# Weight look-ahead and the placement of residual stores and norm work in the seven-product projections

A Trainium2 kernel in Tile, reviewed for correctness before it was run.

## The reference

~~~python
import jax, jax.numpy as jnp
from jax import lax
import numpy as np
D_MODEL = 1024
BATCH = 1
SEQ = 512
DEPTH = 2
N_A = DEPTH // 2
N_B = DEPTH - N_A
N_HEADS = 16
HEAD_DIM = D_MODEL // N_HEADS
CONV_W = 3
D_FF = 2816
Q_BLOCK = 128
EPS = 1e-6
kernel_name = "yoco_shortconv_fox_hybrid"
def rmsnorm(x, g):
    xf = x.astype(jnp.float32)
    y = xf * lax.rsqrt(jnp.mean(xf * xf, axis=-1, keepdims=True) + EPS)
    return (y * g).astype(x.dtype)
def causal_dwconv(u, w):
    width = w.shape[0]
    s = u.shape[1]
    up = jnp.pad(u, ((0, 0), (width - 1, 0), (0, 0)))
    return sum(up[:, i:i + s] * w[i] for i in range(width))
def short_conv_mixer(xn, w_in, conv_w, w_out):
    proj = xn @ w_in
    b, c, h = jnp.split(proj, 3, axis=-1)
    u = causal_dwconv(c * h, conv_w)
    return (b * u) @ w_out
def conv_ffn(xn, w_up, conv_w, w_down):
    up = xn @ w_up
    a, g = jnp.split(up, 2, axis=-1)
    a = causal_dwconv(a, conv_w)
    return (jax.nn.silu(a) * g) @ w_down
def forgetting_attention(q, k, v, c):
    bsz, nh, s_len, hd = q.shape
    nb = s_len // Q_BLOCK
    scale = hd ** -0.5
    qb = q.reshape(bsz, nh, nb, Q_BLOCK, hd).transpose(2, 0, 1, 3, 4)
    cb = c.reshape(bsz, nh, nb, Q_BLOCK).transpose(2, 0, 1, 3)
    kpos = jnp.arange(s_len)
    def one_block(args):
        q_i, c_i, i = args
        s = jnp.einsum('bhqd,bhkd->bhqk', q_i, k, preferred_element_type=jnp.float32) * scale
        s = s + c_i[..., None] - c[:, :, None, :]
        qpos = i * Q_BLOCK + jnp.arange(Q_BLOCK)
        s = jnp.where(kpos[None, :] <= qpos[:, None], s, -jnp.inf)
        p = jax.nn.softmax(s, axis=-1)
        return jnp.einsum('bhqk,bhkd->bhqd', p.astype(v.dtype), v)
    o = lax.map(one_block, (qb, cb, jnp.arange(nb)))
    return o.transpose(1, 0, 3, 2, 4).reshape(bsz, s_len, nh * hd)
def setup_inputs(seed: int = 0) -> dict:
    key = jax.random.key(seed)
    ks = jax.random.split(key, 17)
    f32 = jnp.float32
    out_scale = (2 * DEPTH) ** -0.5
    def nrm(k, shape, scale):
        return jax.random.normal(k, shape, f32) * scale
    def gain(k, shape):
        return 1.0 + 0.02 * jax.random.normal(k, shape, f32)
    x = nrm(ks[0], (BATCH, SEQ, D_MODEL), 1.0)
    attn_norm = gain(ks[1], (DEPTH, D_MODEL))
    ffn_norm = gain(ks[2], (DEPTH, D_MODEL))
    a_w_in = nrm(ks[3], (N_A, D_MODEL, 3 * D_MODEL), D_MODEL ** -0.5)
    a_conv = nrm(ks[4], (N_A, CONV_W, D_MODEL), CONV_W ** -0.5)
    a_w_out = nrm(ks[5], (N_A, D_MODEL, D_MODEL), out_scale * D_MODEL ** -0.5)
    kv_norm = gain(ks[6], (D_MODEL,))
    w_kvf = jnp.concatenate([
        nrm(ks[7], (D_MODEL, 2 * D_MODEL), D_MODEL ** -0.5),
        nrm(ks[8], (D_MODEL, N_HEADS), 0.1 * D_MODEL ** -0.5),
    ], axis=1)
    b_f = jax.random.uniform(ks[9], (N_HEADS,), f32, 1.0, 6.0)
    k_norm = gain(ks[10], (HEAD_DIM,))
    b_w_qg = nrm(ks[11], (N_B, D_MODEL, 2 * D_MODEL), D_MODEL ** -0.5)
    q_norm = gain(ks[12], (N_B, HEAD_DIM))
    b_w_out = nrm(ks[13], (N_B, D_MODEL, D_MODEL), out_scale * D_MODEL ** -0.5)
    ffn_w_up = nrm(ks[14], (DEPTH, D_MODEL, 2 * D_FF), D_MODEL ** -0.5)
    ffn_conv = nrm(ks[15], (DEPTH, CONV_W, D_FF), CONV_W ** -0.5)
    ffn_w_down = nrm(ks[16], (DEPTH, D_FF, D_MODEL), out_scale * D_FF ** -0.5)
    return {"x": x, "attn_norm": attn_norm, "ffn_norm": ffn_norm,
            "a_w_in": a_w_in, "a_conv": a_conv, "a_w_out": a_w_out,
            "kv_norm": kv_norm, "w_kvf": w_kvf, "b_f": b_f, "k_norm": k_norm,
            "b_w_qg": b_w_qg, "q_norm": q_norm, "b_w_out": b_w_out,
            "ffn_w_up": ffn_w_up, "ffn_conv": ffn_conv, "ffn_w_down": ffn_w_down}
def reference(x, attn_norm, ffn_norm, a_w_in, a_conv, a_w_out, kv_norm, w_kvf, b_f,
              k_norm, b_w_qg, q_norm, b_w_out, ffn_w_up, ffn_conv, ffn_w_down):
    bsz, s_len, d = x.shape
    k = v = c = None
    for l in range(DEPTH):
        if l < N_A:
            xn = rmsnorm(x, attn_norm[l])
            x = x + short_conv_mixer(xn, a_w_in[l], a_conv[l], a_w_out[l])
        else:
            if l == N_A:
                h = rmsnorm(x, kv_norm)
                kvf = h @ w_kvf
                k_s = kvf[..., :d].reshape(bsz, s_len, N_HEADS, HEAD_DIM)
                v_s = kvf[..., d:2 * d].reshape(bsz, s_len, N_HEADS, HEAD_DIM)
                f_logit = (kvf[..., 2 * d:] + b_f).astype(jnp.float32)
                k = rmsnorm(k_s, k_norm).transpose(0, 2, 1, 3)
                v = v_s.transpose(0, 2, 1, 3)
                c = jnp.cumsum(jax.nn.log_sigmoid(f_logit), axis=1).transpose(0, 2, 1)
            j = l - N_A
            xn = rmsnorm(x, attn_norm[l])
            qg = xn @ b_w_qg[j]
            q = rmsnorm(qg[..., :d].reshape(bsz, s_len, N_HEADS, HEAD_DIM), q_norm[j])
            q = q.transpose(0, 2, 1, 3)
            o = forgetting_attention(q, k, v, c)
            o = o * jax.nn.sigmoid(qg[..., d:])
            x = x + o @ b_w_out[j]
        xn = rmsnorm(x, ffn_norm[l])
        x = x + conv_ffn(xn, ffn_w_up[l], ffn_conv[l], ffn_w_down[l])
    return x
_drawn_inputs = setup_inputs
def setup_inputs(seed=0):
    import zlib
    import numpy as np
    out = dict(_drawn_inputs(seed))
    spreads = {}
    factors = {'attn_norm': 3.323,
     'ffn_norm': 5.113,
     'kv_norm': 25.968,
     'k_norm': 24.21,
     'q_norm': 29.185}
    for name, (base, spread) in spreads.items():
        noise = np.random.default_rng([zlib.crc32(name.encode()), seed]).standard_normal(out[name].shape)
        drawn = base * np.exp(spread * noise) if base else spread * noise
        out[name] = __import__('jax').numpy.asarray(drawn.astype(out[name].dtype))
    for name, factor in factors.items():
        out[name] = (out[name] * factor).astype(out[name].dtype)
    return out
~~~

## The kernel before

This version passed the check below.

Parts that the change does not touch are left out, as marked.

~~~python
from contextlib import ExitStack, contextmanager
import concourse.bass as bass
import concourse.tile as tile
from concourse import mybir
from concourse._compat import with_exitstack
F32 = mybir.dt.float32
F32R = mybir.dt.float32r
BF16 = mybir.dt.bfloat16
AF = mybir.ActivationFunctionType
ALU = mybir.AluOpType
PSUM = bass.MemoryType.PSUM
DRAM = bass.MemoryType.DRAM
P = 128
T = 512
D = 1024
KT = D // P
HT = T // 2
H = 16
NP = H // 2
HD = 64
DFF = 2816
JT = DFF // P
NB = T // P
EPS = 1e-6
PG = {"mix": 0, "ffn0": 8, "kv": 16, "attn": 24, "ffn1": 32}
PC_A = 40
PC_F = (64, 64 + 66)
PC_QN = 196
PC_KN = 197
PC_BF = 198
NPAR = 208
C_ID = 0
C_MASK = 128
C_E = 256
C_ET = 384
NCST = 384 + 1024
@with_exitstack
def trunk(ctx: ExitStack, tc: tile.TileContext, x_t, a_in, a_out, up0, down0, wk, wv, wf, wqg, b_out,
          up1, down1, par, cst, out_t):
    nc = tc.nc
    const = ctx.enter_context(tc.tile_pool(name="const", bufs=1))
    misc = ctx.enter_context(tc.tile_pool(name="misc", bufs=8))
    small = ctx.enter_context(tc.tile_pool(name="small", bufs=3))
    normed_ = ctx.enter_context(tc.tile_pool(name="norm", bufs=16))
    banks = {n: ctx.enter_context(tc.tile_pool(name=n, bufs=b, space=PSUM))
             for n, b in (("mm", 2), ("st", 4), ("at", 2))}
    dram = ctx.enter_context(tc.tile_pool(name="dram", bufs=1, space=DRAM))
    pool = {}
    def stage(*sizes):
        pools = ExitStack()
        pool.clear()
        for name, bufs in sizes:
            pool[name] = pools.enter_context(tc.tile_pool(name=name, bufs=bufs))
        return pools
    count = [0]
    def new(pool, tag, shape, dtype, **kw):
        count[0] += 1
        return pool.tile(shape, dtype, tag=tag, name=f"{tag}_{count[0]}", **kw)
# ... lines 59 to 67 left out
        return new(pool["raw"], "raw", [P, 2 * T], F32)
    def S():
        return new(pool["sum"], "sum", [P, 2 * T], F32)
    turn = [0]
    def bank(name):
        return new(banks[name], name, [P, T], F32)
    def mmps():
        turn[0] += 1
        return bank(("mm", "mm", "st", "st", "st", "st")[turn[0] % 6])
    pr = const.tile([P, NPAR], F32, tag="pr", name="pr")
    cs = const.tile([P, C_ET], F32, tag="cs", name="cs")
    dense = (("raw", 4), ("sum", 4), ("g", 32), ("w", 12))
    pools = stage(*dense)
    x = [G() for _ in range(KT)]
    ones = const.tile([P, P], F32R, tag="ones", name="ones")
    nc.vector.memset(ones.bitcast(F32), 1.0)
    busy = G(F32R)
    nc.vector.memset(busy.bitcast(F32), 0.0)
    idle = bank("at")
    one1 = const.tile([P, 16], F32, tag="one1", name="one1")
    nc.vector.memset(one1, 1.0)
    ident = cs[:, C_ID:C_ID + P]
    def parts(raw, n):
        step = 2 * T if "w" in pool else T
        for c0 in range(0, n, step):
            c1 = min(n, c0 + step)
            if step > T:
                hi, lo = W(F32R), W(F32R)
            else:
                hi, lo = new(pool["whi"], "whi", [P, T], F32R), new(pool["wlo"], "wlo", [P, T], F32R)
            w = c1 - c0
            nc.scalar.copy(out=hi[:, :w], in_=raw[:, c0:c1])
            nc.vector.tensor_tensor(out=lo[:, :w], in0=raw[:, c0:c1], in1=hi[:, :w].bitcast(F32), op=ALU.subtract)
            yield from ((hi[:, c:c + P], lo[:, c:c + P]) for c in range(0, w, P))
    def weights(src):
        raw = R()
        nc.sync.dma_start(out=raw, in_=src)
        yield from parts(raw, D)
    def mac(ps, lh, rh, first, last):
        for h in range(2):
            f = slice(h * T // 2, (h + 1) * T // 2)
            go, end = first and h == 0, last and h == 1
            nc.tensor.matmul(ps[:, f], lhsT=lh[0], rhs=rh[0][:, f], start=go, stop=False, skip_group_check=True)
            nc.tensor.matmul(ps[:, f], lhsT=lh[0], rhs=rh[1][:, f], start=False, stop=False, skip_group_check=True)
            nc.tensor.matmul(ps[:, f], lhsT=lh[1], rhs=rh[0][:, f], start=False, stop=end, skip_group_check=True)
    class Line:
        def __init__(self, ahead, loads):
            self.units, self.loaded, self.ready = [], 0, 0
            self.cap, self.rawcap = ahead, loads
            self.pending = []
        def add(self, unit):
            unit.line, unit.at = self, len(self.units)
            self.units.append(unit)
            return unit
        def load_to(self, n):
            while self.loaded < min(n, len(self.units)):
                self.units[self.loaded].load()
                self.loaded += 1
        def use(self, unit, since=None):
            need, k = 0, (since or unit).at
            while k < len(self.units):
                need += self.units[k].size
                if need > self.cap and k > unit.at:
                    break
                k += 1
            self.load_to(k)
            while self.ready < k:
                self.pending.append(self.units[self.ready].prepare())
                next(self.pending[-1], None)
                self.ready += 1
            need, n = 0, self.ready
            while n < len(self.units):
                need += self.units[n].raws
                if need > self.rawcap:
                    break
                n += 1
            self.load_to(n)
        def step(self):
            for p in self.pending:
                next(p, None)
        def mid(self):
            for p in self.pending:
                for _ in p:
                    pass
            self.pending = []
    class One:
        size, raws = 2, 1
        def __init__(self, src):
            self.src = src
        def load(self):
            self.raw = R()
            nc.sync.dma_start(out=self.raw, in_=self.src)
        def prepare(self):
            self.w = list(parts(self.raw, D))
            yield
    def gemm(unit, xs):
        unit.line.use(unit)
        unit.line.mid()
        ps = mmps()
        for k, w in enumerate(unit.w):
            mac(ps, w, xs[k], k == 0, k == KT - 1)
        return ps
    def gemm2(units, xs, hold=1):
        for unit in units:
            unit.line.use(unit)
            unit.line.mid()
        pss = [mmps() for _ in units]
        for ks in (range(KT - hold), range(KT - hold, KT)):
            for unit, ps in zip(units, pss):
                for k in ks:
                    mac(ps, unit.w[k], xs[k], k == 0, k == KT - 1)
        return pss
    def split(src, hi=None, lo=None, eng=None):
        hi = hi if hi is not None else G(F32R)
        lo = lo if lo is not None else G(F32R)
        nc.scalar.copy(out=hi, in_=src)
        (eng or nc.vector).tensor_tensor(out=lo, in0=src, in1=hi.bitcast(F32), op=ALU.subtract)
        return hi, lo
    def scaled_split(src, gain, at=None):
        hi, lo = at or (G(F32R), G(F32R))
        chain["split"] = nc.scalar.activation(out=hi, in_=src, func=AF.Copy, scale=gain)
        chain["low"] = nc.vector.scalar_tensor_tensor(out=lo, in0=src, scalar=gain, in1=hi.bitcast(F32),
                                                      op0=ALU.mult, op1=ALU.subtract)
        return hi, lo
    chain = {}
    def ordered(ins, to):
        if to is not None:
            tc.add_manual_dep(ins.ins, to.ins.name,
                              mybir.DependencyInfo(mybir.DependencyClass.NoSync, mybir.DependencyReason.DATA),
                              reason="table set")
        return ins
    @contextmanager
    def in_order(*engines):
        traced = nc.cur_bb.bb.instructions
        n = len(traced)
        yield
        for eng in engines:
            own = [i for i in list(traced)[n:] if i.engine == eng.engine]
            for a, b in zip(own[:-1], own[1:]):
                tc.add_manual_dep(b, a.name, mybir.DependencyInfo(mybir.DependencyClass.NoSync,
# ... lines 208 to 222 left out
    class Norm:
# ... lines 224 to 233 left out
        def square(self, k, eng=None):
            sq = M()
            nc.scalar.activation(out=sq, in_=x[k], func=AF.Square)
            if self.acc is not None:
                (eng or nc.gpsimd).tensor_tensor(out=sq, in0=sq, in1=self.acc, op=ALU.add)
            self.acc = sq
        def finish(self):
            ps = bank("at")
            hi, lo = split(self.acc, M(F32R), M(F32R))
            nc.tensor.matmul(ps, lhsT=ones, rhs=hi, start=True, stop=False)
            nc.tensor.matmul(ps, lhsT=ones, rhs=lo, start=False, stop=True)
            v = new(const, "v1", [P, T], F32, bufs=1)
            r = new(const, "r", [P, T], F32, bufs=1)
# ... lines 247 to 270 left out
    class Seven:
# ... lines 272 to 275 left out
        def load(self):
            b = self.b
            self.raw = R(), R()
            for h, r in enumerate(self.raw):
                nc.sync.dma_start(out=r[:, 0:2 * b], in_=self.src[:, 2 * h * b:2 * (h + 1) * b])
        def prepare(self):
            b, (r0, r1) = self.b, self.raw
# ... lines 283 to 288 left out
            for names, raw in (("14", r0), ("75", s), ("63", s2), ("2", r1)):
                n = len(names) * b
                hi = W(F32R)
                lo = hi[:, n:2 * n] if len(names) == 1 else W(F32R)
                nc.scalar.copy(out=hi[:, 0:n], in_=raw[:, 0:n])
                nc.vector.tensor_tensor(out=lo[:, 0:n], in0=raw[:, 0:n], in1=hi[:, 0:n].bitcast(F32), op=ALU.subtract)
# ... lines 295 to 298 left out
        def go(self, names, xs, ks):
            l, r = slice(0, HT), slice(HT, T)
            for m in names:
                ps = {"1": self.b0[:, l], "2": self.b0[:, l], "5": self.b0[:, r], "3": self.b0[:, r],
                      "7": self.b1[:, r], "4": self.b1[:, r], "6": self.b1[:, l]}[m]
                for p in ks:
                    c = slice(p * P, (p + 1) * P)
                    wh, wl = (z[:, c] for z in self.w[m])
                    xh, xl = xs[p][m]
                    nc.tensor.matmul(ps, lhsT=wh, rhs=xh, start=m in "17" and p == 0, stop=False, skip_group_check=True)
                    nc.tensor.matmul(ps, lhsT=wh, rhs=xl, start=False, stop=False, skip_group_check=True)
                    nc.tensor.matmul(ps, lhsT=wl, rhs=xh, start=False, stop=p == self.n - 1, skip_group_check=True)
        def begin(self):
            self.b0, self.b1 = mmps(), mmps()
        def early(self, names, xs, ks):
            for m in names:
                self.go(m, xs, ks)
                if self.n - 1 in ks and m in "56":
                    s = M()
                    nc.scalar.copy(out=s, in_=self.b0 if m == "5" else self.b1)
                    if m == "5":
                        self.v = s
                    else:
                        self.s = s
        def sums(self):
            nc.vector.tensor_tensor(out=self.v, in0=self.v, in1=self.s, op=ALU.add)
            nc.gpsimd.tensor_tensor(out=self.v[:, HT:T], in0=self.v[:, 0:HT], in1=self.v[:, HT:T], op=ALU.add)
        def late(self, names, xs):
            self.go(names, xs, range(self.n))
    def added(sv, old, new_):
        l, r = slice(0, HT), slice(HT, T)
        (o0, o1), (x0, x1) = old, new_
        nc.gpsimd.tensor_tensor(out=o0[:, r], in0=o0[:, r], in1=sv.v[:, l], op=ALU.add)
        nc.vector.tensor_tensor(out=x1, in0=o1, in1=sv.v, op=ALU.subtract)
        nc.vector.tensor_tensor(out=x1[:, l], in0=x1[:, l], in1=sv.b1[:, r], op=ALU.subtract)
        return o0
    def conv(src, col):
        y = M()
        nc.scalar.activation(out=y, in_=src, func=AF.Copy, scale=pr[:, col + 2:col + 3])
        nc.vector.scalar_tensor_tensor(out=y[:, 1:T], in0=src[:, 0:T - 1], scalar=pr[:, col + 1:col + 2],
                                       in1=y[:, 1:T], op0=ALU.mult, op1=ALU.add)
        nc.vector.scalar_tensor_tensor(out=y[:, 2:T], in0=src[:, 0:T - 2], scalar=pr[:, col:col + 1],
                                       in1=y[:, 2:T], op0=ALU.mult, op1=ALU.add)
        return y
    def back(m, src=None):
        t = new(misc, "ld", [P, T], F32, bufs=3)
        nc.sync.dma_start(out=t, in_=(src or xsp)[m])
        return t
    def project(src, hs, norm, pss):
        for m in range(KT):
            if m < len(pss):
                ps = pss[m]
            else:
                ps = gemm(src[m], hs)
            old = back(m)
            x[m] = G()
            nc.vector.tensor_tensor(out=x[m], in0=ps, in1=old, op=ALU.add)
            if norm is not None:
                norm.add(m)
            nc.sync.dma_start(out=xsp[m], in_=x[m])
    class Project:
        def __init__(self, line, src, n):
            self.n = n
            self.sevens = [line.add(Seven(z, n)) for z in src]
        def run(self, xs, norm, last=False, hold=False, old=None):
            n, sevens = self.n, self.sevens
            if hold:
                for sv, names in zip(sevens[:2], ("1576", "157")):
                    sv.line.use(sv, sevens[0])
                    if sv is sevens[1]:
                        sv.line.step()
                    sv.begin()
                    sv.early(names, xs, range(n - 1))
                for sv, names in zip(sevens[:2], ("1576", "157")):
                    sv.early(names, xs, (n - 1,))
            for q, sv in enumerate(sevens):
                if hold and q < 2:
                    if q == 1:
                        sv.line.use(sv)
                        sv.early("6", xs, range(n))
                else:
                    sv.line.use(sv)
                    sv.begin()
                    sv.early("1576", xs, range(n))
                sv.line.mid()
                olds = [back(m, old) for m in (2 * q, 2 * q + 1)]
                sv.sums()
                sv.late("234", xs)
                self.end(q, sv, norm, last, olds)
        def end(self, q, sv, norm, last, old):
            l, r = slice(0, HT), slice(HT, T)
            m0, m1 = 2 * q, 2 * q + 1
            for m in (m0, m1):
                x[m] = G()
            o0 = added(sv, old, (x[m0], x[m1]))
            if last:
                nc.scalar.dma_start(out=out_t[m1], in_=x[m1])
            if last and q == KT // 2 - 1:
                for f, eng in ((r, nc.scalar), (l, nc.sync)):
                    nc.vector.tensor_tensor(out=x[m0][:, f], in0=sv.b0[:, f], in1=o0[:, f], op=ALU.add)
                    eng.dma_start(out=out_t[m0][:, f], in_=x[m0][:, f])
            else:
                nc.vector.tensor_tensor(out=x[m0], in0=sv.b0, in1=o0, op=ALU.add)
                if last:
                    nc.sync.dma_start(out=out_t[m0], in_=x[m0])
            for m in (m0, m1):
                if norm is not None:
                    norm.add(m)
                if not last:
                    nc.sync.dma_start(out=xsp[m], in_=x[m])
    def half(f, k):
        return f[:, (k % 2) * T:(k % 2 + 1) * T]
    def mixer(line, norm, nxt, first):
        tiles_ = {}
        for i, c in [(1, 0), (1, 1), (1, 2)] + [(i, c) for i in range(2, KT) for c in range(3)]:
            tiles_[i, c] = line.add(One(a_in[i, c]))
        out = Project(line, a_out, KT // 2)
        seq = ffn_line(line, up0, down0)
        bu = []
        for i in range(KT):
            ph, pc, pb = first if i == 0 else (None, None, None)
            if i == 1:
                ph = early
            elif i:
                ph = gemm(tiles_[i, 0], norm.xs)
            if i == 0:
                early = gemm(tiles_[1, 0], norm.xs)
                r, _ = norm.finish()
                r2 = M()
                nc.scalar.activation(out=r2, in_=r, func=AF.Square)
            hr = M()
            nc.vector.tensor_tensor(out=hr, in0=ph, in1=r2, op=ALU.mult)
            if pc is None:
                pc = gemm(tiles_[i, 1], norm.xs)
            ch = M()
            nc.vector.tensor_tensor(out=ch, in0=pc, in1=hr, op=ALU.mult)
            u = conv(ch, PC_A + 3 * i)
            nc.gpsimd.tensor_tensor(out=u, in0=u, in1=r, op=ALU.mult)
            if pb is None:
                pb = gemm(tiles_[i, 2], norm.xs)
            if i % 2 == 0:
                f = S()
            nc.vector.tensor_tensor(out=half(f, i), in0=pb, in1=u, op=ALU.mult)
            if i % 2:
                bu.append(operands(f))
        out.run(bu, nxt, hold=True, old=x_t)
        return seq
    def ffn_line(line, up, down):
        seq, k0 = [], 0
        for j in range(JT):
            seq.append(("up", j, [line.add(One(up[j, c])) for c in range(2)]))
            if j in (8, 16, JT - 1):
                n = (j + 1) // 2 - k0
                seq.append(("down", j, Project(line, [z[:, 4 * k0 * P:4 * (k0 + n) * P] for z in down], n)))
                k0 += n
        return seq
    def ffn(seq, col, norm, nxt, last=False):
        r = None
        us, late = [], None
        for kind, j, w in seq:
            if kind == "down":
                if j < JT - 1:
                    w.run(us, None)
                    us = []
                else:
                    late()
                    w.run(us, nxt, last=last, hold=True)
                continue
            if late:
                late()
                late = None
            if j == 0:
                pa, pg = gemm2(w, norm.xs)
                r, _ = norm.finish()
            else:
                pa = gemm(w[0], norm.xs)
            a = M()
            nc.vector.tensor_tensor(out=a, in0=pa, in1=r, op=ALU.mult)
            y = conv(a, col + 3 * j)
            act_silu(out=y, in_=y, func=AF.Silu)
            if j > 0:
                pg = gemm(w[1], norm.xs)
            g = M()
            nc.vector.tensor_tensor(out=g, in0=pg, in1=r, op=ALU.mult)
# ... lines 483 to 488 left out
    def attention(norm, nxt_norm):
        xkv = norm.xs
        use_exp_ln()
        csp = dram.tile([H, T], F32, tag="csp", name="csp")
# ... lines 493 to 495 left out
        E = const.tile([P, P], F32R, tag="E", name="E")
        identb = const.tile([P, P], BF16, tag="identb", name="identb")
        maskb = const.tile([P, P], BF16, tag="maskb", name="maskb")
# ... lines 499 to 501 left out
        for q, (a, b) in enumerate(zip(etf, (et0, et1))):
            nc.sync.dma_start(out=a, in_=cst[:, C_ET + q * T:C_ET + (q + 1) * T])
            nc.vector.tensor_copy(out=b, in_=a)
        def ET(t):
            return (et0, et1)[t // 4][:, (t % 4) * P:(t % 4 + 1) * P]
        qg = const.tile([P, 16], F32, tag="qg", name="qg")[:, 0:1]
        nc.vector.tensor_scalar_mul(out=qg, in0=pr[:, PC_QN:PC_QN + 1], scalar1=HD ** -0.5)
        kg = pr[:, PC_KN:PC_KN + 1]
        wfr = M()
        nc.sync.dma_start(out=wfr[:, 0:KT * H], in_=wf)
        whl = G(F32R)[:, 0:KT * 48].rearrange("p (k c) -> p k c", c=48)
        nc.vector.memset(whl.bitcast(F32), 0.0)
# ... lines 514 to 518 left out
        for half in range(2):
            pv = [bank(n) for n in (("mm", "mm", "st", "st"), ("st", "st", "mm", "mm"))[half]]
            for u in range(4):
                raw = R()
                nc.sync.dma_start(out=raw, in_=wv[half, u])
                w = []
                for c in (0, T):
# ... lines 526 to 534 left out
                if u < 3:
                    for k2 in range(2):
                        for t in range(NB):
                            step(t, k2)
                    if half == 0 and u == 1:
                        r, v1 = norm.finish()
                    if half == 0 and u == 2:
                        rt = const.tile([P, 16], F32, tag="rt", name="rt")[:, 0:NB]
# ... lines 543 to 551 left out
            for t in range(NB):
                for e in range(2):
# ... lines 554 to 558 left out
                    nc.vector.scalar_tensor_tensor(out=v[:, :, 1 - e], in0=src, scalar=rt[:, t:t + 1],
                                                   in1=v[:, :, e].bitcast(F32), op0=ALU.mult, op1=ALU.subtract)
        pf = bank("at")
        for k in range(KT):
            nc.tensor.matmul(pf[:48], lhsT=whl[:, k, :], rhs=xkv[k][0], start=k == 0, stop=False)
# ... lines 564 to 582 left out
        nc.vector.tensor_tensor_scan(out=cc[:H], data0=z[:H], data1=z[:H], initial=0.0,
                                     op0=ALU.add, op1=ALU.bypass)
        nc.sync.dma_start(out=csp, in_=cc[:H])
        cq = const.tile([P, NB, H], F32, tag="cq", name="cq")
        def own_decay():
# ... lines 588 to 608 left out
        def fill(n):
            while n > 0:
                able = [j for j in jobs[:2] if j.k < len(j.xs)]
                if able:
                    j = able[0]
                    if j.k == 0:
                        j.load()
                        j.ps = bank("mm")
                        if len(jobs) > 1 and j is jobs[0]:
                            jobs[1].load()
                    mac(j.ps, j.w[j.k], j.xs[j.k], j.k == 0, j.k == KT - 1)
# ... lines 620 to 627 left out
        nc.vector.tensor_scalar_mul(out=ev, in0=v1[:H], scalar1=EPS)
        def raw_head(ps, at=None):
            raw = at or G()
            nc.scalar.copy(out=raw, in_=ps)
            sq = M()
            nc.scalar.activation(out=sq, in_=ps, func=AF.Square)
            return raw, split(sq, M(F32R), M(F32R), nc.gpsimd)
        def sums(pss, m, sq, first, last):
            nc.tensor.matmul(pss[:H], lhsT=E[:, m * H:(m + 1) * H], rhs=sq[0], start=first, stop=False)
            nc.tensor.matmul(pss[:H], lhsT=E[:, m * H:(m + 1) * H], rhs=sq[1], start=False, stop=last)
        ys = []
        for _ in range(3):
# ... lines 640 to 649 left out
        def normed(raw, yy, t, gain, eng=None):
            ps = bank("st")
            nc.tensor.matmul(ps, lhsT=ET(t), rhs=yy, start=True, stop=True)
            k = M()
            nc.vector.scalar_tensor_tensor(out=k, in0=raw, scalar=gain, in1=ps, op0=ALU.mult, op1=ALU.mult)
            return split(k, eng=eng or nc.gpsimd)
        kraw, qraw, qsq, sgs = {}, {}, {}, {}
        pss = bank("at")
        def k_done(m):
            def fn(ps):
# ... lines 660 to 699 left out
        class Pair:
            def __init__(self, t):
# ... lines 702 to 705 left out
                self.mx, self.bb, self.sm = (new(small, tag, [P, 4, NB], F32)[:, 0:2] for tag in ("mx", "bb", "sm"))
            def at(self, e, i):
                if i == 3:
                    return self.sA[e]
# ... lines 710 to 714 left out
            def decay(self, q, k):
                self.q, self.k = q, k
                self.nck = []
                for e in range(2):
                    n = new(misc, "ld", [P, T], F32, bufs=3)
                    nc.sync.dma_start(out=n, in_=csp[2 * self.t + e].partition_broadcast(P))
                    self.nck.append(n)
            def scores(self, i):
# ... lines 723 to 730 left out
                for e in range(2):
                    nc.tensor.matmul(pss[e][:, q], lhsT=identb, rhs=maskb, start=False, stop=True)
                    nc.vector.tensor_tensor_reduce(out=self.at(e, i), in0=pss[e][:, 0:w], in1=self.nck[e][:, 0:w],
                                                   op0=ALU.add, op1=ALU.max, scale=1.0, scalar=-3.0e38,
                                                   accum_out=self.mx[:, e, i:i + 1])
            def softmax(self, i):
# ... lines 737 to 740 left out
                for e in range(2):
                    s = self.at(e, i)
                    act_el(out=s, in_=s, func=AF.Exp, bias=bb[:, e:e + 1], scale=1.0, accum_out=sm[:, e:e + 1])
                nc.vector.reciprocal(out=sm, in_=sm)
                for e in range(2):
                    s = self.at(e, i)
                    nc.gpsimd.tensor_scalar(out=s, in0=s, scalar1=sm[:, e:e + 1], scalar2=1.0,
                                            op0=ALU.mult, op1=ALU.mult)
            def transposed(self, cols):
                ps = bank("st")
                for e, j, c0 in cols:
                    for i in range(j, NB):
                        d = c0 + (i - j) * P
                        nc.tensor.transpose(out=ps[:, d:d + P], in_=self.at(e, i)[:, j * P:(j + 1) * P],
                                            identity=ident)
                return split(ps, new(pool["pt"], "pt", [P, T], F32R), new(pool["pt"], "pt", [P, T], F32R))
            def pv(self, e, j, c0, hl, first=False, last=False):
                n = T - j * P
                half, c = divmod(self.t, 4)
                v = vs[j][2 * half + e][:, c * P:c * P + P]
                for q in range(2):
                    nc.tensor.matmul(self.po[e][:, j * P:T], lhsT=v, rhs=hl[q][:, c0:c0 + n],
                                     start=first and q == 0, stop=last and q == 1)
            def gate(self):
                o = M()
# ... lines 766 to 776 left out
        for m in range(2):
            jobs.append(Job(b_out[m], og, kept.append))
        def need(d, t):
            while t not in d:
                fill(1)
            return d[t]
        need(qraw, 1)
        fill(5)
        q_norm(0)
# ... lines 786 to 791 left out
        for t in range(NP + 1):
            more = t + 1 < NP
            prev, cur = cur, Pair(t) if t < NP else None
            if prev:
                prev.po = [bank("at"), bank("at")]
            if cur:
                cur.decay(q_, k_)
                cur.scores(0)
            if more and t % 2 == 1:
                need(qraw, t + 2)
                q_norm((t + 1) // 2)
            if prev:
# ... lines 804 to 807 left out
            if prev:
                a1 = prev.transposed([(0, 1, 0), (0, 3, 384)])
                prev.pv(0, 0, 0, a0, first=True)
            if cur:
                cur.softmax(1)
# ... lines 813 to 828 left out
            if prev:
                prev.pv(1, 0, 0, b0, first=True)
            fill(1)
            if more:
                q_ = normed(qraw[t + 1], ys[(t + 1) // 2 % 2], t + 1, qg[:, 0:1], nc.vector)
                k_ = normed(kraw[t + 1], ys[2], t + 1, kg)
            fill(1)
            if prev:
                prev.pv(0, 2, 0, c2, last=True)
                prev.pv(1, 2, 256, c2)
            fill(1)
            if prev:
                prev.pv(1, 1, 0, b1)
                prev.pv(1, 3, 384, b1, last=True)
            fill(6)
            if prev:
                need(sgs, t - 1)
                prev.gate()
        fill(2 * KT)
        w2 = list(weights(b_out[2]))
        ps2 = bank("st")
        for k in range(KT - 1):
            mac(ps2, w2[k], og[k], k == 0, False)
        og.append(ends[0])
        fill(2)
        mac(ps2, w2[KT - 1], og[KT - 1], False, True)
        kept.append(ps2)
        line = Line(8, 2)
        project([line.add(One(z)) if m >= len(kept) else None for m, z in enumerate(b_out)], og, nxt_norm, kept)
    use_exp_ln()
    xsp = dram.tile([KT, P, T], F32, tag="xsp", name="xsp")
    for _ in range(9):
        nc.tensor.matmul(idle, lhsT=ones, rhs=busy, start=True, stop=True)
    n1 = Norm("mix")
    first = [mmps() for _ in range(3)]
    raws = [[G() for _ in range(2)] for _ in range(3)]
    def load_x(k):
        nc.sync.dma_start(out=x[k], in_=x_t[k])
    def load_w(i, c):
        nc.sync.dma_start(out=raws[i][c], in_=a_in[0, i][:, c * T:(c + 1) * T])
    nc.sync.dma_start(out=pr, in_=par)
    load_x(0)
    for i in range(3):
        load_w(i, 0)
    load_x(1)
    load_x(2)
    for i in range(3):
        load_w(i, 1)
    for k in range(3, KT):
        load_x(k)
    nc.gpsimd.dma_start(out=cs, in_=cst[:, 0:C_ET])
    ws = [[], [], []]
    def split_w(i):
        rw = raws[i][len(ws[i]) // 4]
        hi, lo = split(rw)
        ws[i].extend((hi[:, c:c + P], lo[:, c:c + P]) for c in range(0, T, P))
    with in_order(nc.scalar, nc.vector):
        for k in range(KT):
            n1.split(k)
            for i in range(3):
                if k in (0, 2):
                    split_w(i)
                mac(first[i], ws[i][k], n1.xs[k], k == 0, k == KT - 1)
    pinned = nc.scalar, nc.vector, nc.gpsimd
    n2 = Norm("ffn0")
    line = Line(14, 4)
    n3 = Norm("kv")
    with tc.issue_after(chain["split"].ins), tc.issue_after(chain["low"].ins), in_order(*pinned):
        for k in range(KT):
            n1.square(k, nc.vector)
            x[k] = None
        seq = mixer(line, n1, n2, first)
        ffn(seq, PC_F[0], n2, n3)
    pools.close()
    n4 = Norm("ffn1")
    with stage(("raw", 3), ("whi", 4), ("wlo", 4), ("g", 42), ("pt", 6), ("s", 10)):
        attention(n3, n4)
    with stage(*dense):
        with in_order(*pinned):
            ffn(ffn_line(Line(14, 4), up1, down1), PC_F[1], n4, None, last=True)
def kernel(**inputs):
    import numpy as np
    import concourse.bacc as _bacc
    from concourse.bass_utils import run_bass_kernel_spmd as _run
    f = np.float32
    inp = {k: np.asarray(v) for k, v in inputs.items()}
    def tiles(w):
        k, m = w.shape
        return w.reshape(k // P, P, m // P, P).transpose(2, 1, 0, 3).reshape(m // P, P, k)
    def pairs(w, cuts):
        t = tiles(w)
        t = t.reshape(t.shape[0] // 2, 2, P, -1, 2, P)
        a = [t[:, i, :, c0:c1, e].reshape(t.shape[0], P, -1)
             for c0, c1 in zip(cuts[:-1], cuts[1:]) for i, e in ((0, 0), (1, 1), (0, 1), (1, 0))]
        return np.concatenate(a, axis=2)
    def columns(v):
        return v.reshape(-1, P).T
    arrays = {}
    arrays["x_t"] = inp["x"][0].T.reshape(KT, P, T)
    w = tiles(inp["a_w_in"][0]).reshape(3, KT, P, D)
    arrays["a_in"] = np.stack([w[2], w[1], w[0]], axis=1)
    arrays["a_out"] = pairs(inp["a_w_out"][0], (0, KT // 2))
    for l in range(2):
        u = tiles(inp["ffn_w_up"][l]).reshape(2, JT, P, D)
        arrays[f"up{l}"] = np.stack([u[0], u[1]], axis=1)
        arrays[f"down{l}"] = pairs(inp["ffn_w_down"][l], (0, 4, 8, JT // 2))
    wkvf = inp["w_kvf"]
    arrays["wk"] = tiles(wkvf[:, :D])
    arrays["wv"] = (wkvf[:, D:2 * D].reshape(4, 2, P, 2, 4, 2, HD).transpose(3, 0, 2, 1, 5, 4, 6)
                    .reshape(2, 4, P, 2 * T))
    arrays["wf"] = wkvf[:, 2 * D:].reshape(KT, P, H).transpose(1, 0, 2).reshape(P, KT * H)
    arrays["wqg"] = tiles(inp["b_w_qg"][0]).reshape(2, NP, P, D)
    arrays["b_out"] = tiles(inp["b_w_out"][0])
    par = np.zeros((P, NPAR), f)
    for name, v in (("mix", inp["attn_norm"][0]), ("ffn0", inp["ffn_norm"][0]), ("kv", inp["kv_norm"]),
                    ("attn", inp["attn_norm"][1]), ("ffn1", inp["ffn_norm"][1])):
        par[:, PG[name]:PG[name] + KT] = columns(v)
    par[:, PC_A:PC_A + 24] = inp["a_conv"][0].reshape(3, KT, P).transpose(2, 1, 0).reshape(P, 24)
    for l in range(2):
        par[:, PC_F[l]:PC_F[l] + 66] = inp["ffn_conv"][l].reshape(3, JT, P).transpose(2, 1, 0).reshape(P, 66)
    par[:, PC_QN] = np.concatenate([inp["q_norm"][0]] * 2)
    par[:, PC_KN] = np.concatenate([inp["k_norm"]] * 2)
    par[:H, PC_BF] = inp["b_f"]
    arrays["par"] = par
    cst = np.zeros((P, NCST), f)
    cst[:, C_ID:C_ID + P] = np.eye(P)
    cst[:, C_MASK:C_MASK + P] = np.triu(np.ones((P, P)), 1) * -1.0e30
    for t in range(NP):
        for e in range(2):
            cst[64 * e:64 * e + 64, C_E + t * H + 2 * t + e] = 1.0
            for row in (0, 32):
                cst[row + 2 * t + e, C_ET + t * P + 64 * e:C_ET + t * P + 64 * e + 64] = 1.0
    arrays["cst"] = cst
    arrays = {k: np.ascontiguousarray(v) for k, v in arrays.items()}
    nc = _bacc.Bacc("TRN2", target_bir_lowering=False, num_devices=1)
    order = ["x_t", "a_in", "a_out", "up0", "down0", "wk", "wv", "wf", "wqg", "b_out", "up1", "down1", "par", "cst"]
    args = [nc.dram_tensor(k, arrays[k].shape, F32, kind="ExternalInput").ap() for k in order]
    args.append(nc.dram_tensor("out_t", (KT, P, T), F32, kind="ExternalOutput").ap())
    with tile.TileContext(nc) as tc:
        trunk(tc, *args)
    r = _run(nc, [arrays], core_ids=[0])
    got = np.asarray(r.results[0]["out_t"])
    return np.ascontiguousarray(got.reshape(D, T).T)[None]
~~~

## The change

The change keeps the tensor engine fed between consecutive seven-product blocks of a projection. The next block's weight preparation is issued before the vector adds that close the current block, through a new `use_next`. The residual store and the next norm's square and split move into `store`, which runs after the following block's first products. text: see below

~~~diff
--- before.py
+++ after.py
@@ -126,9 +126,9 @@
         def use(self, unit, since=None):
             need, k = 0, (since or unit).at
             while k < len(self.units):
                 need += self.units[k].size
-                if need > self.cap and k > unit.at:
+                if need > self.cap and k > (since or unit).at + 1:
                     break
                 k += 1
             self.load_to(k)
             while self.ready < k:
@@ -141,8 +141,11 @@
                 if need > self.rawcap:
                     break
                 n += 1
             self.load_to(n)
+        def use_next(self, unit):
+            if unit.at + 1 < len(self.units):
+                self.use(self.units[unit.at + 1])
         def step(self):
             for p in self.pending:
                 next(p, None)
         def mid(self):
@@ -373,20 +376,24 @@
                     sv.early(names, xs, (n - 1,))
             for q, sv in enumerate(sevens):
                 if hold and q < 2:
                     if q == 1:
-                        sv.line.use(sv)
                         sv.early("6", xs, range(n))
                 else:
-                    sv.line.use(sv)
+                    if q == 0:
+                        sv.line.use(sv)
                     sv.begin()
                     sv.early("1576", xs, range(n))
+                if q:
+                    self.store(q - 1, norm, last)
                 sv.line.mid()
                 olds = [back(m, old) for m in (2 * q, 2 * q + 1)]
                 sv.sums()
                 sv.late("234", xs)
-                self.end(q, sv, norm, last, olds)
-        def end(self, q, sv, norm, last, old):
+                sv.line.use_next(sv)
+                self.end(q, sv, last, olds)
+            self.store(q, norm, last)
+        def end(self, q, sv, last, old):
             l, r = slice(0, HT), slice(HT, T)
             m0, m1 = 2 * q, 2 * q + 1
             for m in (m0, m1):
                 x[m] = G()
@@ -400,13 +407,14 @@
             else:
                 nc.vector.tensor_tensor(out=x[m0], in0=sv.b0, in1=o0, op=ALU.add)
                 if last:
                     nc.sync.dma_start(out=out_t[m0], in_=x[m0])
-            for m in (m0, m1):
+        def store(self, q, norm, last):
+            for m in (2 * q, 2 * q + 1):
+                if not last:
+                    nc.sync.dma_start(out=xsp[m], in_=x[m])
                 if norm is not None:
                     norm.add(m)
-                if not last:
-                    nc.sync.dma_start(out=xsp[m], in_=x[m])
     def half(f, k):
         return f[:, (k % 2) * T:(k % 2 + 1) * T]
     def mixer(line, norm, nxt, first):
         tiles_ = {}
@@ -890,9 +898,9 @@
                     split_w(i)
                 mac(first[i], ws[i][k], n1.xs[k], k == 0, k == KT - 1)
     pinned = nc.scalar, nc.vector, nc.gpsimd
     n2 = Norm("ffn0")
-    line = Line(14, 4)
+    line = Line(12, 4)
     n3 = Norm("kv")
     with tc.issue_after(chain["split"].ins), tc.issue_after(chain["low"].ins), in_order(*pinned):
         for k in range(KT):
             n1.square(k, nc.vector)
@@ -904,9 +912,9 @@
     with stage(("raw", 3), ("whi", 4), ("wlo", 4), ("g", 42), ("pt", 6), ("s", 10)):
         attention(n3, n4)
     with stage(*dense):
         with in_order(*pinned):
-            ffn(ffn_line(Line(14, 4), up1, down1), PC_F[1], n4, None, last=True)
+            ffn(ffn_line(Line(12, 4), up1, down1), PC_F[1], n4, None, last=True)
 def kernel(**inputs):
     import numpy as np
     import concourse.bacc as _bacc
     from concourse.bass_utils import run_bass_kernel_spmd as _run
~~~

## The check

The check is the build for the chip, then a run in the instruction-level simulator with its race detector on. The run must end, and the outputs must be finite and agree with the reference within bounds. The ways it can end:

A. it passes
B. a data race: two accesses to the same memory (SBUF, PSUM or DRAM) that nothing orders, a PSUM bank conflict among them
C. a semaphore race: a wait that different increments can meet, or an increment or clear that is not ordered with a wait and can change what the wait sees
D. deadlock or hang: instructions wait on each other for ever, whether the build finds the cycle, the simulator stops, or the run times out
E. NaN or inf turns up in an output or on the way
F. wrong values: finite, but they differ from the reference by more than the check allows
G. a read of memory that was never written or still holds another tile's data, or an access out of bounds
H. the build refuses the kernel: no space, an operand or instruction that the hardware rules do not allow, or a check of the builder such as low-precision accumulation
I. the chip stops the program with an error

## The review, before the run

The main risk is a slot cycle. Scalar, vector and GpSimd are pinned to trace order by `in_order(*pinned)`. A weight split that now precedes `end` must therefore not wait for anything that `end` or `store` produces.

**"w" pool, 12 slots.** One `Seven` takes 7 tiles: hi and lo for "14", "75" and "63", and one shared tile for "2". The yields in `prepare` are not shown. The use of `step()` before products "157" suggests one after "14" and one after "75".
- Steady trip: after `mid`, block q holds 5 tiles (its "75" pair is spent) and block q+1 holds 7, which makes 12. `use_next` then wants 2 for block q+2. They come from block q once `sv.late("234", xs)` has run.
- Those matmuls need only the early copies, `xs` and weights already prepared, all earlier in the trace. They do not need `end(q)`.
- With need 14 > 12, `k > (since or unit).at + 1` still admits the second Seven and stops at the third. The hold prologue with `since=sevens[0]` selects the same two units as before.
- From the last Seven: `use(sv_3)` admits 7+2+2 = 11, so two Ones. After its late products, `use_next` brings this to six Ones, exactly 12 tiles, and every tile of block 3 is released by then. A cap of 14 would have made a seventh One wait for a matmul that needs the coming norm, so the reduction to 12 matters.
- `gemm2`: `use` of unit 1 prepares a seventh One while unit 0 is unread. That copy waits for unit 0's matmuls. They need `xs[7]` from `store(3)`, earlier in the trace. The old cap ran two Ones further ahead here.
- Two Ones plus a Seven make 11. A single One plus a Seven makes 9.

**Preparation complete before use.** Block q+1 starts in the use issued for block q, and `sv.line.mid()` finishes it during block q. With hold, product "6" of block 1 comes after block 0's `mid`. The removed `sv.line.use(sv)` is supplied by block 0's `use_next`. At a line's end, `if unit.at + 1 < len(self.units)` guards the call.

**"raw" and "sum".** Only one Seven is pending at a time, so its two sums fit in 4 slots even if one `f` is live. Raw loads may outrun their 4 slots, as before. They wait for `mid`, which needs no store or `back` traced after it, and sync is not pinned.

**"g", 32 slots.** Four operand pairs probably take 28 tiles. Each x pair now lives until the next block's `store`, so up to 4 are live, which makes 32. Even two spare slots would do, because `store(q-1)` is traced before `end(q)` allocates.

**misc and "norm".** v, s, the accumulator and a new square stay within 8. The three "ld" slots are released by `end`, as before. In the projections, the norm's 16 tiles are reused only after the previous norm's gemms have been traced.

**PSUM.** Each block takes two of six rotating banks. Block 3 reuses banks that `end(0)` freed. Start flags and product order are unchanged, and bank accesses stay ordered by Tile.

**DRAM `xsp`.** `back(m)` reads before `store` of the same m writes. The final `self.store(q, norm, last)` follows the loop, so the next projection, `finish` and `pools.close()` see complete data. Nothing rewrites `x[2q]` or `x[2q+1]` between `end` and `store`. With `last`, `store` does nothing and the output DMAs remain in `end`.

**Other callers.** `project` uses `Line(8, 2)` with units of size 2. Four fit and the fifth breaks under either condition, so it is unchanged. The new `end` signature matches its only call.

**Numerics.** The same instructions act on the same operands. The order of squares within a norm is unchanged.

The place that deserves the least trust is `use_next` after a projection's last Seven. It fills all 12 weight slots ahead of `end` and relies on hidden sizes and yields in `Seven`. The count closes because every release there depends only on late matmuls.

Chances: A 0.87, B 0.02, C 0.01, D 0.06, E 0.005, F 0.015, G 0.01, H 0.005, I 0.005.

Forecast: A

## The result

The version passed the check.

## An earlier try

An earlier version of this change deadlocked:

~~~text
DeadlockException: Deadlock detected!
Tile ld_482_3556 (needed by I-3557, InstDMACopy from kernel.py::348) is waiting for a slot of tag 'ld' of pool 'misc' (bufs=3); all of that tag's slots are held by ld_311_2229, ld_312_2231, ld_481_3554.
Tile w_319_2283 (needed by I-2285, InstTensorCopy from kernel.py::99) is waiting for a slot of tag 'w' of pool 'w' (bufs=12); all of that tag's slots are held by w_290_2135, w_291_2136, w_292_2139, w_293_2140, w_294_2143, w_295_2144, w_313_2271, w_314_2272, w_315_2275, w_316_2276, w_317_2279, w_318_2280.
Tile raw_324_2293 (needed by I-2294, InstDMACopy from kernel.py::162) is waiting for a slot of tag 'raw' of pool 'raw' (bufs=4); all of that tag's slots are held by raw_298_2151, raw_321_2287, raw_322_2289, raw_323_2291.
Tile mm_371_2594 (needed by I-2595, InstMatmult from kernel.py::110) is waiting for a slot of tag 'mm' of pool 'mm' (bufs=2); all of that tag's slots are held by mm_301_2159, mm_358_2517.
Tile st_377_2656 (needed by I-2657, InstMatmult from kernel.py::110) is waiting for a slot of tag 'st' of pool 'st' (bufs=4); all of that tag's slots are held by st_302_2160, st_336_2323, st_337_2324, st_352_2455.
[cut]
~~~

From that version to this one:

~~~diff
--- before.py
+++ after.py
@@ -121,19 +121,19 @@
             return unit
         def load_to(self, n):
             while self.loaded < min(n, len(self.units)):
                 self.units[self.loaded].load()
                 self.loaded += 1
         def use(self, unit, since=None):
             need, k = 0, (since or unit).at
             while k < len(self.units):
                 need += self.units[k].size
-                if need > self.cap and k > unit.at:
+                if need > self.cap and k > (since or unit).at + 1:
                     break
                 k += 1
             self.load_to(k)
             while self.ready < k:
                 self.pending.append(self.units[self.ready].prepare())
                 next(self.pending[-1], None)
                 self.ready += 1
             need, n = 0, self.ready
             while n < len(self.units):
@@ -893,33 +893,33 @@
     with in_order(nc.scalar, nc.vector):
         for k in range(KT):
             n1.split(k)
             for i in range(3):
                 if k in (0, 2):
                     split_w(i)
                 mac(first[i], ws[i][k], n1.xs[k], k == 0, k == KT - 1)
     pinned = nc.scalar, nc.vector, nc.gpsimd
     n2 = Norm("ffn0")
-    line = Line(14, 4)
+    line = Line(12, 4)
     n3 = Norm("kv")
     with tc.issue_after(chain["split"].ins), tc.issue_after(chain["low"].ins), in_order(*pinned):
         for k in range(KT):
             n1.square(k, nc.vector)
             x[k] = None
         seq = mixer(line, n1, n2, first)
         ffn(seq, PC_F[0], n2, n3)
     pools.close()
     n4 = Norm("ffn1")
     with stage(("raw", 3), ("whi", 4), ("wlo", 4), ("g", 42), ("pt", 6), ("s", 10)):
         attention(n3, n4)
     with stage(*dense):
         with in_order(*pinned):
-            ffn(ffn_line(Line(14, 4), up1, down1), PC_F[1], n4, None, last=True)
+            ffn(ffn_line(Line(12, 4), up1, down1), PC_F[1], n4, None, last=True)
 def kernel(**inputs):
     import numpy as np
     import concourse.bacc as _bacc
     from concourse.bass_utils import run_bass_kernel_spmd as _run
     f = np.float32
     inp = {k: np.asarray(v) for k, v in inputs.items()}
     def tiles(w):
         k, m = w.shape
         return w.reshape(k // P, P, m // P, P).transpose(2, 1, 0, 3).reshape(m // P, P, k)
~~~

## Why

**The earlier try decides the riskiest place.** It already had `use_next`, but ran `Line(14, 4)` with the old `use` rule. Its message starts with an "ld" tile, which is a consequence. The "w" line holds the cause.

The numbers locate it:
- `ld_312_2231` is the second `back` of a block. One DMA, the two adds of `sums` and 36 matmuls lead to 2271, the number of `w_313`. Thirty-six is `late("234")` with n = 4.
- Between `st_302_2160` and `ld_311_2229` there is room for `early` (48 matmuls, two tiles, two copies) and for 16 more numbers. Two stores with squares and splits fill those exactly, so the norm is present.
- Only the mixer's output projection has both n = 4 and a norm. The pair 311/312 is followed by no other "ld" tile until `ld_481`, so this is its last block, q = 3.

In code order:
- `use_next` of block 2 prepared three Ones, `w_290` to `w_295`, because 7 + 2 + 2 + 2 = 13 fits under 14.
- `use_next` of block 3 admitted seven Ones. Three more took `w_313` to `w_318`, which makes 12 slots. `w_319`, the seventh One's high part, came next at `nc.scalar.copy(out=hi[:, :w], in_=raw[:, c0:c1])`.
- `end` of block 3 follows, then `store(3)`, then the first `gemm2`.

The waiter is traced before `end`; the matmuls that free `w_290` are traced after it. Those matmuls need `xs[6]` and `xs[7]`, which come from `store(3)` and so from the x tiles of `end(3)`. The vector adds of `end(3)` stand behind the seventh One's subtract on the pinned vector queue. That subtract needs the waiting copy. The cycle is closed. `ld_311`, `ld_312`, `mm_301` and `st_302` stay held because the vector instructions of `end(3)` never ran.

**Why this version holds.** With `Line(12, 4)`, `use(sv_3)` admits 7 + 2 + 2 = 11, so two Ones. The following `use_next` brings the total to six Ones, which is exactly 12 tiles. No seventh is requested before `end`. Block 3's own tiles are released by its late products: in the failed run no slot was held by a Seven. The version before could use 14 because nothing called `use` between the last block's late products and its `end`.

**The overlap of two Sevens.** Two Sevens need 14 slots, above the new cap. `if need > self.cap and k > (since or unit).at + 1:` still admits the second. With cap 12 and the old rule, the preparation of blocks 2 and 3 would only have begun in `use_next`, after the `mid` of the block before, and `sv.early("1576", xs, range(n))` wants four products. The `mid` that finishes it comes later. Not run. The third Seven breaks in every case, also with `since=sevens[0]`.

**Steady trips.** Starting block q+2 inside `use_next(q)` needs slots from block q's `late`, traced just before. It does not need `end(q)`.

**Deferred stores.** `self.store(q - 1, norm, last)` precedes `back` and `end` of block q. The final `self.store(q, norm, last)` stands after the loop, so `store` runs for every pair of x tiles. Leaving that line out would lose the last pair for the norm. Not run.

**Not settled.** The cap and the rule changed together, so no run separates them. By the count above, 14 with the new rule would still admit the seventh One. The yields of `Seven.prepare` are in lines left out. No time is shown, so the gain is unknown.

## On a chip

The pass says nothing of whether the earlier preparation really shortens the gaps between blocks, and no run on a chip is shown. This matters because the Trainium skill's page "TensorE: Matmul & The Clock Gate" says that the array's clock depends on recent activity, so the benefit has to be measured there.

## The review in hindsight

The forecast was right. The step that decided it was the count after a projection's last Seven: "brings this to six Ones, exactly 12 tiles", with the remark that "A cap of 14 would have made a seventh One wait for a matmul that needs the coming norm". The earlier try failed in just that way, at the seventh One after the mixer's output projection. The review also chose the right place to trust least.

It held the pinned engine order against every new position of a weight split and asked whether each release depended on `end` or `store`. That question separates this version from the failed one.

One small slip: "The old cap ran two Ones further ahead here." In `gemm2`, `use` of unit 1 admits units 1 to 7 under a cap of 14 and units 1 to 6 under 12. The difference is one One. Nothing in the verdict rested on it.

## What to carry to other kernels

When preparation is moved ahead of the work that closes a step, recount the look-ahead cap against the real number of slots. A cap above the slots can be harmless while everything that a release needs from the pinned engines is traced before the waiter, and can close a cycle once part of it is traced behind the waiter. Check the boundary where units of one kind give way to another, because the trip after the last large unit can admit several small ones at once. In a deadlock message, look for the waiter that stands earliest in code order; the first line printed may be only a consequence.
